# A change to a kernel

A Trainium2 kernel in raw Bass for eight cores. Each change is traced through the code before it is run; then its result is given, and at the end why.

## The inputs

From the reference program:

~~~python
D_MODEL = 1024
BATCH = 16
SEQ = 2048
DEPTH = 1
DEC_BATCH = 8
DEC_SEQ = 32
PAST_LEN = 1024
CHUNK = 64
PLE_DIM = 256
EPS = 1e-6
NEG_INF = -1e30
N_HEADS_A = 16
HEAD_DIM_A = 64
ATT_WIDTH = N_HEADS_A * HEAD_DIM_A
LEFT_CHUNKS = 8
ATT_PAST = LEFT_CHUNKS * CHUNK
BAND = ATT_PAST + CHUNK
REL_CLIP = 128
SSM_EXPAND = 2
D_INNER = SSM_EXPAND * D_MODEL
SSM_HEAD_DIM = 64
N_HEADS_S = D_INNER // SSM_HEAD_DIM
N_GROUPS = 4
HEADS_PER_GROUP = N_HEADS_S // N_GROUPS
D_STATE = 128
SSM_CONV = 4
CONV_DIM = D_INNER + 2 * N_GROUPS * D_STATE
D_FF = 3 * D_MODEL
FFN_CONV = 3
IN_SIZES = (ATT_WIDTH, ATT_WIDTH, ATT_WIDTH, D_INNER, CONV_DIM, N_HEADS_S, 2 * D_MODEL)
N_IN = 3 * ATT_WIDTH + D_INNER + CONV_DIM + N_HEADS_S + 2 * D_MODEL
def setup_inputs(seed: int = 0) -> dict:
    key = jax.random.key(seed)
    ks = jax.random.split(key, 40)
    f32 = jnp.float32
    def nrm(k, shape, s):
        return s * jax.random.normal(k, shape, f32)
    l_att = min(ATT_PAST, PAST_LEN)
    dt0 = jnp.exp(jax.random.uniform(ks[20], (DEPTH, N_HEADS_S), f32, math.log(1e-3), math.log(1e-1)))
    dt_bias = dt0 + jnp.log(-jnp.expm1(-dt0))
    a_log = jnp.log(jax.random.uniform(ks[21], (DEPTH, N_HEADS_S), f32, 1.0, 16.0))
    return {
        'x_prompt': nrm(ks[0], (BATCH, SEQ, D_MODEL), 1.0),
        'x_sample': nrm(ks[1], (DEC_BATCH, DEC_SEQ, D_MODEL), 1.0),
        'cache_k': nrm(ks[2], (DEPTH, DEC_BATCH, l_att, N_HEADS_A, HEAD_DIM_A), 1.0),
        'cache_v': nrm(ks[3], (DEPTH, DEC_BATCH, l_att, N_HEADS_A, HEAD_DIM_A), 1.0),
        'state_ssm': nrm(ks[4], (DEPTH, DEC_BATCH, N_HEADS_S, SSM_HEAD_DIM, D_STATE), 0.1),
        'state_conv_ssm': nrm(ks[5], (DEPTH, DEC_BATCH, SSM_CONV - 1, CONV_DIM), 1.0),
        'state_conv_ffn': nrm(ks[6], (DEPTH, DEC_BATCH, FFN_CONV - 1, 2 * D_FF), 1.0),
        'p_prompt': nrm(ks[7], (DEPTH, BATCH, SEQ, PLE_DIM), 1.0),
        'p_sample': nrm(ks[8], (DEPTH, DEC_BATCH, DEC_SEQ, PLE_DIM), 1.0),
        'g_mix': 1.0 + nrm(ks[9], (DEPTH, D_MODEL), 0.05),
        'w_in': nrm(ks[10], (DEPTH, D_MODEL, N_IN), D_MODEL ** -0.5),
        'b_gate': nrm(ks[11], (DEPTH, 2 * D_MODEL), 0.01),
        'g_q': 1.0 + nrm(ks[12], (DEPTH, HEAD_DIM_A), 0.05),
        'g_k': 1.0 + nrm(ks[13], (DEPTH, HEAD_DIM_A), 0.05),
        'rel_bias': nrm(ks[14], (DEPTH, N_HEADS_A, 2 * REL_CLIP + 1), 0.1),
        'conv_ssm_w': nrm(ks[15], (DEPTH, SSM_CONV, CONV_DIM), SSM_CONV ** -0.5),
        'conv_ssm_b': nrm(ks[16], (DEPTH, CONV_DIM), 0.01),
        'dt_bias': dt_bias,
        'a_log': a_log,
        'd_skip': 1.0 + nrm(ks[17], (DEPTH, N_HEADS_S), 0.1),
        'g_ssm': 1.0 + nrm(ks[18], (DEPTH, D_INNER), 0.05),
        'w_proj_a': nrm(ks[19], (DEPTH, ATT_WIDTH, D_MODEL), ATT_WIDTH ** -0.5),
        'w_proj_b': nrm(ks[22], (DEPTH, D_INNER, D_MODEL), D_INNER ** -0.5),
        'w_out': nrm(ks[23], (DEPTH, D_MODEL, D_MODEL), D_MODEL ** -0.5),
        'g_ffn': 1.0 + nrm(ks[24], (DEPTH, D_MODEL), 0.05),
        'w_up': nrm(ks[25], (DEPTH, D_MODEL, 2 * D_FF), D_MODEL ** -0.5),
        'ffn_conv_w': nrm(ks[26], (DEPTH, FFN_CONV, 2 * D_FF), FFN_CONV ** -0.5),
        'ffn_conv_b': nrm(ks[27], (DEPTH, 2 * D_FF), 0.01),
        'w_down': nrm(ks[28], (DEPTH, D_FF, D_MODEL), D_FF ** -0.5),
        'g_ple': 1.0 + nrm(ks[29], (DEPTH, D_MODEL), 0.05),
        'w_ple_gate': nrm(ks[30], (DEPTH, D_MODEL, D_MODEL), D_MODEL ** -0.5),
        'w_ple': nrm(ks[31], (DEPTH, PLE_DIM, D_MODEL), PLE_DIM ** -0.5),
    }
~~~

## The kernel

This version passes the check below. Parts that the changes do not touch are left out, as marked.

~~~python
import numpy as np
from contextlib import ExitStack
import concourse.bass as bass
import concourse.mybir as mybir
from concourse.bass_utils import run_bass_kernel_spmd
F32 = mybir.dt.float32
BF16 = mybir.dt.bfloat16
AF = mybir.ActivationFunctionType
ALU = mybir.AluOpType
AX = mybir.AxisListType
EPS = 1e-6
D = 1024
# ... lines 13 to 16 left out
for _name, _w in [('gmix', 8), ('gffn', 8), ('gple', 8), ('gq', 1), ('gk', 1), ('bgate', 16), ('cw', 96), ('cb', 24),
                  ('fw', 144), ('fb', 48), ('dtb', 32), ('alog', 32), ('dskip', 16), ('gssm', 16), ('ch', 16)]:
# ... lines 19 to 24 left out
    def at(self, t, u=0, back=0):
        return self.handle, self.step * max(0, t * self.per + u + 1 - back)
    def inc(self, t, u=0):
        assert self.count == t * self.per + u, (self.handle, self.count, t, u)
        self.count += 1
        return self.handle, self.step
class Tile:
    def __init__(self, t, kind, s, ti, NT):
        self.t, self.s, self.ti = t, s, ti
        self.sample = kind == 's'
        self.bs = 32 if self.sample else 128
        self.nb = 1 if self.sample else 4
        self.ncol = self.bs * self.nb
        self.first = self.sample or ti == 0
        self.last = self.sample or ti == NT - 1
        self.t0 = 0 if self.sample else ti * 512
# ... lines 41 to 45 left out
        else:
            groups = []
            for kbs in ([(-1,), (0,), (-4, 1), (-3, 2), (-2, 3)] if ti else [(0,), (1, 3), (2,)]):
                c, g = 0, []
                for kb in kbs:
                    q0, q1 = max(kb, 0), min(kb + 4, 3)
                    g.append((self.cur if kb >= 0 else 1 - self.cur, kb % 4, 128, q0, q1 - q0 + 1, c, kb - q0 + 4))
                    c += 128 * (q1 - q0 + 1)
                groups.append(g)
        for g in groups:
            near, far = [], []
            for (_, _, nk, q0, n, c, k) in g:
# ... lines 58 to 61 left out
                elif k == 3:
# ... lines 63 to 67 left out
def build(SEQ, NSEQ=2, SAMPLE=True):
# ... lines 69 to 110 left out
    W_V, W_Q, W_DT, W_X, W_Z = 0, 2, 6, (7, 8, 10, 11, 13, 15), (9, 12, 14, 16)
# ... lines 112 to 116 left out
    W_PB = len(plan)
# ... lines 118 to 129 left out
        for (wap, r0, nk, c0, ncol) in plan[j]:
# ... lines 131 to 141 left out
    for i, T in enumerate([T for T in tiles if T.last]):
        T.e = i
    NTILES = len(tiles)
    n = 0
    for T in tiles:
        T.ub = n
        n += 8 * T.nu
    stg_base, n = [], 0
    for T in tiles:
        if T.last:
            stg_base.append(n)
            n += 8 + 2 * T.nb
    with ExitStack() as st:
        def sb(name, shape, dt):
            return st.enter_context(nc.sbuf_tensor(name, list(shape), dt))
        def sig(name, per, step=1):
            return Sig(st.enter_context(nc.semaphore(name)), per, step)
        xt = sb("xt", [128, 4, D], F32)
        hTw = sb("hTw", [128, 8, 516], BF16)
        hT = hTw[:, :, 4:516]
# ... lines 162 to 174 left out
        uhalo = sb("uhalo", [128, 48, 2], F32)
        cst = sb("cst_sb", [128, NCST], F32)
        mk = sb("mk_sb", [128, 6, 128], BF16)
        identf = sb("identf", [128, 128], F32)
# ... lines 179 to 184 left out
        PS = st.enter_context(nc.psum_tensor("PS", [128, 4096], F32))
        def bank(i):
            return PS[:, i * 512:(i + 1) * 512]
        def bankb(i):
            return PS[:, i * 512:(i + 1) * 512].bitcast(BF16)
        def C(name, i=0, n=1):
            return cst[:, _off[name] + i:_off[name] + i + n]
# ... lines 192 to 195 left out
        aneg = C('alog', 0, 32)
# ... lines 197 to 202 left out
        def sc2(i):
            return PS[:, i * 1024:(i + 1) * 1024].rearrange("p (h c) -> p h c", h=2)
# ... lines 205 to 211 left out
        t1 = R1[:, :, :].rearrange("p c t -> p (c t)").bitcast(F32)[:, 0:4096].rearrange("p (c t) -> p c t", c=8)
# ... lines 213 to 228 left out
        yv = [scr_f(14336 + i * 2048, 512) for i in range(2)]
        sm = scr_f(18432, 512)
        def x_tm(T, b):
            return kTb[1 - T.cur][:, :, :].rearrange("p c t -> p (c t)")[:, (b % 2) * 2048:(b % 2 + 1) * 2048]
        def yg(T, b):
            return vb[1 - T.cur][:, :, :].rearrange("p b c -> p (b c)")[:, (b % 2) * 2048:(b % 2 + 1) * 2048]
        def dg(T):
            return vb[1 - T.cur][:, :, :].rearrange("p b c -> p (b c)")[:, 4096:4224]
        exo_all = sm[:, 0:384].rearrange("p (b c) -> p b c", c=96)
        a_hi_all = sm[:, 384:448].bitcast(BF16)
        a_lo_all = sm[:, 448:512].bitcast(BF16)
        ssy = ssb[:, 8:16]
        tmpB = [scr_f(i * 2048, 512) for i in range(2)]
        cac = [[scr_f(o, 512) for o in (4096 + k * 4096, 6144 + k * 4096, k * 2048)] for k in range(2)]
        gl = [scr_f(12288 + i * 2048, 512) for i in range(2)]
        pet = scr_b(16384, 1024).rearrange("p (c t) -> p c t", c=2)
        def cv2(i):
# ... lines 246 to 251 stand in the diff
        l_cst, l_mk, l_id, l_bx = (sig(n, 1, 16) for n in ("l_cst", "l_mk", "l_id", "l_bx"))
        l_hst, l_ck = (sig(n, 1, 16) for n in ("l_hst", "l_ck"))
        l_cv = sig("l_cv", 4, 16)
        l_w = [sig("l_w%d" % i, 1, 16) for i in range(NSLOT)]
        o_w = [sig("o_w%d" % i, 1, 16) for i in range(NSLOT)]
        l_x = [sig("l_x%d" % i, 1, 16) for i in range(4)]
        l_xr = [sig("l_xr%d" % i, 1, 16) for i in range(4)]
        o_y = [sig("o_y%d" % i, 1, 16) for i in range(4)]
        l_pe = sig("l_pe", 1, 16)
# ... lines 261 to 267 stand in the diff
        d_past = sig("d_past", 4)
        p_qk, a_qsq, p_qn, a_qln, a_qrs, d_qk = (sig(n, 16) for n in ("p_qk", "a_qsq", "p_qn", "a_qln", "a_qrs", "d_qk"))
        d_knf, p_kt, a_kst = (sig(n, 8) for n in ("d_knf", "p_kt", "a_kst"))
        p_v, a_v, d_vst = (sig(n, 8) for n in ("p_v", "a_v", "d_vst"))
        p_z, a_z = sig("p_z", 16), sig("a_z", 16)
        p_x, a_xc, d_xt, a_xs = sig("p_x", 24), sig("a_xc", 24), sig("d_xt", 72), sig("a_xs", 24)
        p_dt, d_dt = sig("p_dt", 1), sig("d_dt", 1)
        p_sc, a_ex, d_pt, p_pv = (sig(n, 1) for n in ("p_sc", "a_ex", "d_pt", "p_pv"))
        a_dln, a_drc, d_ya = (sig(n, 8) for n in ("a_dln", "a_drc", "d_ya"))
        a_dt, d_ac, p_cum, a_cum, d_spl, d_w2 = sig("a_dt", 3), sig("d_ac", 4), sig("p_cum", 2), sig("a_cum", 1), sig("d_spl", 10), sig("d_w2", 1)
        l_seg, l_sc = sig("l_seg", 16, 16), sig("l_sc", 8, 16)
        o_seg = sig("o_seg", 1, 16)
        p_cb, a_cb, p_xm, a_xm = sig("p_cb", 4), sig("a_cb", 4), sig("p_xm", 12), sig("a_xm", 12)
        p_seg, a_dec, d_xw, d_m, p_y, p_yo, p_st = (sig(n, 16) for n in ("p_seg", "a_dec", "d_xw", "d_m", "p_y", "p_yo", "p_st"))
        d_tm, d_yv, g_yg, g_hd, d_hs, a_hb = (sig(n, 16) for n in ("d_tm", "d_yv", "g_yg", "g_hd", "d_hs", "a_hb"))
# ... lines 283 to 289 stand in the diff
        def w_loads(i):
            return sum(len(plan[k]) if k < NPLAN else 1 for k in range(i % NSLOT, i + 1, NSLOT))
        def last_use(t, j):
            T = tiles[t]
            if j < W_Q:
                return p_v.at(t, (j + 1) * T.nb - 1)
            if j < W_DT:
                return p_qk.at(t, 4 * (j - W_Q) + 3)
            if j == W_DT:
                return p_dt.at(t)
            if j in W_X:
                return p_x.at(t, 4 * W_X.index(j) + 3)
            if j in W_Z:
                return p_z.at(t, (W_Z.index(j) + 1) * T.nb - 1)
            if j < W_PA:
                return p_g.at(t, 4 * (j - W_G) + 3)
            if j < W_PB:
                return p_pa.at(t, 4 * (j - W_PA) + 3)
# ... lines 308 to 311 left out
            if j < W_D:
                return p_u.at(t, 4 * (j - W_U) + 3)
# ... lines 314 to 317 left out
        def pe_program(pe):
            def mm_fm(out, slot, c, src, ncol, nk=8, koff=0, start=True, stop=True):
                ins = None
                for kc in range(nk):
                    ins = pe.matmul(out, lhsT=slot[:, kc, c * 128:(c + 1) * 128], rhs=src[:, koff + kc, 0:ncol],
                                    start=(start and kc == 0), stop=(stop and kc == nk - 1))
                return ins
            def mm_tm(out, slot, src, b, bs, nk=8, ncols=512, koff=0, start=True, stop=True):
                ins = None
                for kc in range(nk):
                    ins = pe.matmul(out, lhsT=src[:, koff + kc, b * 128: b * 128 + bs], rhs=slot[:, kc, 0:ncols],
                                    start=(start and kc == 0), stop=(stop and kc == nk - 1))
# ... lines 330 to 334 left out
            def rms_T(T, w, b):
# ... lines 336 to 339 left out
                for kc in range(8):
                    ins = pe.transpose(out=bankb(6 + b % 2)[:, kc * 128: kc * 128 + T.bs], in_=xnb[b % 2][0:T.bs, kc * 128:(kc + 1) * 128],
                                       identity=identb[0:T.bs, 0:T.bs])
                ins.then_inc(*p_xT.inc(T.t, u))
            def qk_norm(T, c):
# ... lines 345 to 348 left out
                if c >= 8 and T.last:
# ... lines 350 to 352 left out
                    for b in range(T.nb):
                        ins = pe.transpose(out=bank(4)[0:T.bs, b * 128:(b + 1) * 128], in_=knf[:, T.cols(b)], identity=identf[:, :])
                    ins.then_inc(*p_kt.inc(T.e, c - 8))
            def v_proj(T):
                nb = T.nb
                if T.t > 0 and tiles[T.t - 1].last:
                    pe.wait_ge(*a_end.at(tiles[T.t - 1].e, 5))
                for u in range(2 * nb):
                    blk, b = divmod(u, nb)
                    if b == 0:
                        slot = weights(T, W_V + blk)
                    if blk == 0:
                        pe.wait_ge(*d_hT.at(T.t, b))
                    if u >= 2:
                        pe.wait_ge(*a_v.at(T.t, u - 2))
                        if T.last:
                            pe.wait_ge(*d_vst.at(T.e, u - 2))
                    elif u == 1 and nb == 1:
                        pe.wait_ge(*a_v.at(T.t, 0))
                    mm_tm(bank(4 + u % 2)[0:T.bs, :], slot, hT, b, T.bs).then_inc(*p_v.inc(T.t, u))
            def qk(T):
                t, ncol = T.t, T.ncol
                for c in range(16):
                    if c % 4 == 0:
                        slot = weights(T, W_Q + c // 4)
                    if c == 0 and t > 0:
                        pe.wait_ge(*d_p.at(t - 1, 15))
                    elif c == 2:
                        pe.wait_ge(*a_v.at(t, 2 * T.nb - 1))
                        if T.last:
                            pe.wait_ge(*d_vst.at(T.e, 2 * T.nb - 1))
                    elif c >= 4:
                        pe.wait_ge(*d_qk.at(t, c - 4))
                    mm_fm(bank((0, 1, 5, 6)[c % 4])[:, 0:ncol], slot, c % 4, hT, ncol).then_inc(*p_qk.inc(t, c))
# ... lines 387 to 389 left out
            def z_unit(T, u):
                blk, b = divmod(u, T.nb)
                slot = weights(T, W_Z[blk])
                if u >= 2:
                    pe.wait_ge(*a_z.at(T.t, u - 2))
                mm_tm(bank(6 + u % 2)[0:T.bs, :], slot, hT, b, T.bs).then_inc(*p_z.inc(T.t, u))
            def dt_proj(T):
                slot, ins = weights(T, W_DT), None
                for b in range(T.nb):
                    ins = mm_tm(bank(3)[0:T.bs, 32 * b:32 * b + 32], slot, hT, b, T.bs, ncols=32)
                ins.then_inc(*p_dt.inc(T.t))
            def conv_half(T, pair, slot, c, width, half):
                t0, ins = 5 - width + 256 * half, None
                for kc in range(8):
                    ins = pe.matmul(cv2(pair)[:, half, 0:255 + width], lhsT=slot[:, kc, c * 128:(c + 1) * 128],
                                    rhs=hTw[:, kc, t0:t0 + 255 + width], start=(kc == 0), stop=(kc == 7))
                return ins
            def conv_sample(T, pair, slot, c, width, q0, row):
                pe.transpose(out=cv2(pair)[:, 0, 0:width - 1], in_=row, identity=identf[q0:q0 + width - 1, q0:q0 + width - 1])
                ins = None
                for kc in range(8):
                    ins = pe.matmul(cv2(pair)[:, 0, width - 1:width + 31], lhsT=slot[:, kc, c * 128:(c + 1) * 128], rhs=hTw[:, kc, 4:36],
                                    start=(kc == 0), stop=(kc == 7))
                return ins
            def x_proj(T):
# ... lines 415 to 417 left out
                if T.last:
# ... lines 419 to 421 left out
                for c in range(24):
                    slot = weights(T, W_X[c // 4])
                    if c >= 3:
                        pe.wait_ge(*d_xt.at(t, 3 * (c - 3) + 2))
                    if T.sample:
                        q0 = 32 * (c // 8)
                        conv_sample(T, c % 3, slot, c % 4, 4, q0, xt[q0:q0 + 3, 1, (c % 8) * 128:(c % 8 + 1) * 128]).then_inc(*p_x.inc(t, c))
                    else:
                        conv_half(T, c % 3, slot, c % 4, 4, 0)
                        conv_half(T, c % 3, slot, c % 4, 4, 1).then_inc(*p_x.inc(t, c))
                    for u in z_after(T, c):
                        z_unit(T, u)
            def scores(T, j):
# ... lines 435 to 440 left out
                for (sl, bk, nk, q0, n, c, k) in T.units[j % T.nu][0]:
                    for half in range(2):
                        p0 = half * 64
                        ins = pe.matmul(sc2(j % 2)[0:nk, half, c: c + n * nq], lhsT=kTb[sl][p0:p0 + 64, hp, bk * 128: bk * 128 + nk],
                                        rhs=qT[p0:p0 + 64, hp, q0 * 128: q0 * 128 + n * nq], start=True, stop=True, skip_group_check=True)
                ins.then_inc(*p_sc.inc(T.ub + j))
            def values(T, j):
# ... lines 448 to 451 left out
                elif first and hp == 1:
                    pe.wait_ge(*a_cum.at(T.t, 1 if T.sample else 0))
                    pe.wait_ge(*d_spl.at(T.t, 9))
                elif first and T.last and hp == 0:
                    pe.wait_ge(*a_kst.at(T.e, 7))
                ins = None
                for i, (sl, bk, nk, q0, n, c, k) in enumerate(T.units[j % T.nu][0]):
                    cols, w, start = slice(q0 * 128, q0 * 128 + n * nq), n * nq, first and i == 0
# ... lines 460 to 483 left out
            def ssd_sums(T):
# ... lines 485 to 496 left out
                pe.transpose(out=bank(7)[0:n, 128:128 + nt], in_=lnd[0:nt, 0:n], identity=identf[0:nt, 0:nt]).then_inc(*p_cum.inc(t, 1))
            def ssd_cb(T, b):
# ... lines 499 to 501 left out
                elif b > 0:
# ... lines 503 to 509 left out
            def ssd_x(T, b, k):
# ... lines 511 to 516 left out
                for i, c in enumerate(((16, 17, 18, 19, 0, 1, 2, 3), range(4, 12), range(12, 16))[k]):
                    ins = pe.transpose(out=bankb(4)[0:nt, i * 128:(i + 1) * 128], in_=R1[:, c, cb], identity=identb)
# ... lines 519 to 555 left out
            def ssd_yT(T, b, k):
                t, nt, nb = T.t, T.bs, T.nb
                bk = 4 + k if b == nb - 1 else 4
                if k == 0:
# ... lines 560 to 562 left out
                    elif b + 2 < nb:
# ... lines 564 to 566 left out
                elif b < nb - 1:
# ... lines 568 to 573 left out
            def gate(T, c):
                if c >= 2:
                    pe.wait_ge(*a_gt.at(T.t, c - 2))
                mm_fm(bank(2 + c % 2)[:, 0:T.ncol], weights(T, W_G + c // 4), c % 4, hT, T.ncol).then_inc(*p_g.inc(T.t, c))
            def proj_a(T, c):
# ... lines 579 to 581 left out
                elif c >= 2:
# ... lines 583 to 612 left out
            def merge(T):
                t, ncol, bs, nb = T.t, T.ncol, T.bs, T.nb
                pe.wait_ge(*d_yb.at(t, 4 * nb - 1))
                for c in range(8):
                    if c % 2 == 0:
                        slot = weights(T, W_PB + c // 2).rearrange("p k (h n) -> p (k h) n", h=2)
                    if c < 2:
                        pe.wait_ge(*d_pa.at(t, 6 + c))
                    else:
                        pe.wait_ge(*d_pb.at(t, 2 * (c - 2)))
                    ins = None
                    for kc in range(16):
                        ins = pe.matmul(bank(c % 2)[:, 0:ncol], lhsT=slot[:, kc, (c % 2) * 128:(c % 2 + 1) * 128], rhs=ybT[:, 0:nb, kc, 0:bs], start=(kc == 0), stop=(kc == 15))
                    ins.then_inc(*p_pb.inc(t, c))
                pe.wait_ge(*d_pb.at(t, 15))
                slots = [weights(T, W_O + half) for half in range(2)]
                for u in range(2 * nb):
                    b, half = divmod(u, 2)
                    if u >= 2:
                        pe.wait_ge(*d_o.at(t, u - 2))
                    mm_tm(bank(u % 2)[0:bs, :], slots[half], mT, b, bs).then_inc(*p_o.inc(t, u))
                    if half == 0 and b >= 2:
# ... lines 635 to 640 stand in the diff
                if T.sample:
                    pe.wait_ge(*l_uh.at(0, 2))
                    pe.wait_ge(*d_hT.at(t, 2 * nb - 1))
                else:
                    pe.wait_ge(*d_hT.at(t, nb + 1))
                for c in range(24):
                    if c % 2 == 0:
# ... lines 648 to 654 stand in the diff
                        if u >= 4:
# ... lines 656 to 666 stand in the diff
                        pe.wait_ge(*g_gu.at(t, 8 * kg + 7))
                        for b in range(nb):
                            if half == 1 and kg == 0:
                                pe.wait_ge(*d_d.at(t, b))
                            elif kg == 0 and b % 2 == 0:
                                pe.wait_ge(*d_ut.at(t, 2 * (44 + b // 2) + 1))
                            ins = mm_tm(bank(b)[0:bs, :], slot, R1, b, bs, koff=8 * kg, start=(kg == 0), stop=(kg == 2))
                            if kg == 2:
                                ins.then_inc(*p_d.inc(t, half * nb + b))
                            elif b == nb - 1:
                                ins.then_inc(*p_dk.inc(t, 2 * half + kg))
            def ple(T, N):
                t, bs, nb = T.t, T.bs, T.nb
                rms_T(T, 2, 0)
                pe.wait_ge(*l_pe.at(t))
                for u in range(2 * nb):
                    half, b = divmod(u, nb)
# ... lines 684 to 694 left out
                    elif u == 1 and nb == 1:
                        pe.wait_ge(*d_p.at(t, 0))
                    mm_tm(bank(bg)[0:bs, :], slotg, hT, b, bs)
                    mm_tm(bank(bg + 1)[0:bs, :], slotp[:, half], pet, b, bs, nk=2).then_inc(*p_p.inc(t, u))
                    if half == 1 and N is not None and b < N.nb:
                        rms_T(N, 0, b)
            def states_out(T):
                e = T.e
                pe.wait_ge(*d_p.at(T.t, 4 * T.nb - 1))
                for q in range(4):
                    ins = None
                    for k in range(4):
                        c = 4 * q + k
                        ins = pe.transpose(out=bank(q)[:, k * 128:(k + 1) * 128], in_=hst[:, c * 128:(c + 1) * 128], identity=identf[:, :])
                    ins.then_inc(*p_end.inc(e, q))
                pe.transpose(out=bank(4)[0:72, 0:128], in_=xhalo[:, :, :].rearrange("p c r -> p (c r)"), identity=identf[:, :]).then_inc(*p_end.inc(e, 4))
                pe.transpose(out=bank(5)[0:96, 0:128], in_=uhalo[:, :, :].rearrange("p c r -> p (c r)"), identity=identf[:, :]).then_inc(*p_end.inc(e, 5))
# ... lines 712 to 715 left out
            for T in tiles:
# ... lines 717 to 725 left out
                if T.last:
                    states_out(T)
        def act_program(act):
            def rms_A(T, w, b):
                t, u, bs = T.t, T.nb * (w - 1) + b, T.bs
                sc = ssb[:, 4 * (b % 2):4 * (b % 2) + 4]
                if w == 1:
                    act.wait_ge(*d_o.at(t, 2 * b + 1))
# ... lines 734 to 737 left out
                act.activation(out=junk[0:bs, :], in_=xt[0:bs, b, :], func=AF.Square, accum_out=sc[0:bs, 0:1]).then_inc(*a_sq.inc(t, u))
                act.wait_ge(*a_sq.at(t, u))
                act.activation(out=sc[0:bs, 1:2], in_=sc[0:bs, 0:1], func=AF.Ln, scale=1.0 / D, bias=EPS).then_inc(*a_rln.inc(t, u))
                act.wait_ge(*a_rln.at(t, u))
                act.activation(out=sc[0:bs, 2:3], in_=sc[0:bs, 1:2], func=AF.Exp, scale=-0.5).then_inc(*a_rms.inc(t, u))
# ... lines 743 to 747 left out
            def rms_rs(T):
                bs, nb = T.bs, T.nb
                act.wait_ge(*a_sq0.at(T.t, nb - 1))
                act.activation(out=ssb[0:bs, 20:20 + nb], in_=ssb[0:bs, 16:16 + nb], func=AF.Ln, scale=1.0 / D, bias=EPS).then_inc(*a_ln0.inc(T.t))
                act.wait_ge(*a_ln0.at(T.t))
                act.activation(out=ssb[0:bs, 24:24 + nb], in_=ssb[0:bs, 20:20 + nb], func=AF.Exp, scale=-0.5).then_inc(*a_rms0.inc(T.t))
# ... lines 754 to 757 left out
            def qk_B(T, c):
# ... lines 759 to 761 left out
                act.activation(out=rs[i][:, 0:ncol], in_=bank(2 + 5 * i)[:, 0:ncol], func=AF.Ln, scale=1.0 / 64, bias=EPS).then_inc(*a_qln.inc(t, c))
                act.wait_ge(*a_qln.at(t, c))
                act.activation(out=rs[i][:, 0:ncol], in_=rs[i][:, 0:ncol], func=AF.Exp, scale=-0.5).then_inc(*a_qrs.inc(t, c))
                if c >= 8 and T.last:
# ... lines 766 to 769 left out
                    act.activation(out=stg[0:T.bs, n % 2, 0:T.nb * 128], in_=bank(4)[0:T.bs, 0:T.nb * 128], func=AF.Copy).then_inc(*a_kst.inc(T.e, c - 8))
            def v_evac(T):
                for u in range(2 * T.nb):
                    blk, b = divmod(u, T.nb)
                    act.wait_ge(*p_v.at(T.t, u))
                    act.activation(out=vbh[T.cur][0:T.bs, b, 8 * blk:8 * blk + 8, 0:64], in_=bank(4 + u % 2)[0:T.bs, :].rearrange("p (h d) -> p h d", d=64), func=AF.Copy).then_inc(*a_v.inc(T.t, u))
# ... lines 776 to 782 left out
            def x_conv(T):
                t = T.t
                for c in range(24):
                    act.wait_ge(*p_x.at(t, c))
                    act.wait_ge(*a_xs.at(t, c, back=3))
                    act.activation(out=cv_out(T, cacc[c % 3]), in_=cv_in(T, c % 3, 0), func=AF.Identity, scale=C('cw', c * 4), bias=C('cb', c)).then_inc(*a_xc.inc(t, c))
# ... lines 789 to 793 left out
            def dt_in(T):
# ... lines 795 to 799 left out
                act.activation(out=dtv, in_=lnx[0:nt, 0:n], func=AF.Ln, bias=1.0).then_inc(*a_dt.inc(t, 1))
# ... lines 801 to 808 left out
            def att_den(T, m):
# ... lines 810 to 814 left out
                act.activation(out=rden[m % 2][:, 0:T.ncol], in_=rden[m % 2][:, 0:T.ncol], func=AF.Exp, scale=-1.0).then_inc(*a_drc.inc(T.t, m))
            def attention(T):
                dt_in(T)
                for j in range(8 * T.nu):
# ... lines 819 to 823 left out
                    if T.sample:
                        act.activation(out=pT[j % 3][:, :, 0:128], in_=sc2(j % 2)[:, :, 0:128], func=AF.Exp, scale=0.125)
                        act.activation(out=pT[j % 3][0:32, :, 128:160], in_=sc2(j % 2)[0:32, :, 128:160], func=AF.Exp, scale=0.125).then_inc(*a_ex.inc(u))
                    else:
                        act.activation(out=pT[j % 3][:, :, 0:w], in_=sc2(j % 2)[:, :, 0:w], func=AF.Exp, scale=0.125).then_inc(*a_ex.inc(u))
# ... lines 829 to 836 left out
            def ssd_cb(T, b):
# ... lines 838 to 841 left out
                act.activation(out=cbm[b % 2][0:nt, :].rearrange("p (g i) -> p g i", g=4)[:, :, 0:nt],
                               in_=bank(4)[0:nt, :].rearrange("p (g i) -> p g i", g=4)[:, :, 0:nt], func=AF.Copy).then_inc(*a_cb.inc(t, b))
            def ssd_x(T, b, k):
# ... lines 845 to 849 left out
                if k == 0:
                    act.activation(out=bm_tm[b % 2][0:nt, :], in_=bankb(4)[0:nt, 0:512], func=AF.Copy)
                    act.activation(out=x[0:nt, 0:512], in_=bankb(4)[0:nt, 512:1024], func=AF.Copy).then_inc(*a_xm.inc(t, u))
                elif k == 1:
                    act.activation(out=x[0:nt, 512:1536], in_=bankb(4)[0:nt, :], func=AF.Copy).then_inc(*a_xm.inc(t, u))
                else:
                    act.activation(out=x[0:nt, 1536:2048], in_=bankb(4)[0:nt, 0:512], func=AF.Copy).then_inc(*a_xm.inc(t, u))
# ... lines 857 to 862 left out
            def ssd_hb(T, u):
# ... lines 864 to 866 left out
                act.activation(out=hbf[:, g * 512:(g + 1) * 512], in_=hst[:, g * 512:(g + 1) * 512], func=AF.Copy).then_inc(*a_hb.inc(T.t, u))
            def gate(T, c):
                th = stg[:, c % 2, 0:T.ncol]
                act.wait_ge(*p_g.at(T.t, c))
                if c == 0 and T.last:
# ... lines 872 to 875 left out
                act.activation(out=th, in_=bank(2 + c % 2)[:, 0:T.ncol], func=AF.Tanh, scale=0.5, bias=C('bgate', c)).then_inc(*a_gt.inc(T.t, c))
                act.wait_ge(*a_gt.at(T.t, c))
                act.activation(out=gates[:, c, 0:T.ncol], in_=th, func=AF.Copy, scale=0.5, bias=0.5).then_inc(*a_g.inc(T.t, c))
            def ssd_norm(T, b):
# ... lines 880 to 888 left out
                act.activation(out=sc[:, 1:2], in_=sc[:, 0:1], func=AF.Ln, scale=1.0 / 2048, bias=EPS).then_inc(*a_ssy.inc(t, 2 * b))
                act.wait_ge(*a_ssy.at(t, 2 * b))
                act.activation(out=sc[:, 2:3], in_=sc[:, 1:2], func=AF.Exp, scale=-0.5).then_inc(*a_ssy.inc(t, 2 * b + 1))
# ... lines 892 to 910 left out
                        ssd_x(T, b + 1, 2)
                    if g == 1 and b > 0:
                        ssd_norm(T, b - 1)
                    for c in range(4 * u // nb, 4 * (u + 1) // nb):
                        gate(T, c)
                ssd_norm(T, nb - 1)
                ssd_hb(T, 4 * nb - 1)
            def merge(T):
                for b in range(T.nb):
                    rms_A(T, 1, b)
            def gelu(T, c):
                act.wait_ge(*d_ut.at(T.t, 4 * c + 3))
                if c >= 2:
                    act.wait_ge(*g_gu.at(T.t, c - 2))
                act.activation(out=gl[c % 2][:, 0:T.ncol], in_=cac[0][c % 3][:, 0:T.ncol], func=AF.Gelu_apprx_tanh).then_inc(*a_gl.inc(T.t, c))
            def ffn(T):
                t = T.t
# ... lines 928 to 937 stand in the diff
                for b in range(T.nb):
                    rms_A(T, 2, b)
            def ple(T, N):
                for u in range(2 * T.nb):
                    b, i = u % T.nb, (u % T.nb) % 2
                    act.wait_ge(*p_p.at(T.t, u))
                    if u >= 2:
                        act.wait_ge(*d_p.at(T.t, 2 * (u - 2) + 1))
                    elif u == 1 and T.nb == 1:
                        act.wait_ge(*d_p.at(T.t, 1))
                    act.activation(out=sgt[i][0:T.bs, :], in_=bank(2 * i)[0:T.bs, :], func=AF.Sigmoid).then_inc(*a_p.inc(T.t, u))
                    if N is not None:
                        if u < N.nb:
                            rms_sq(N, u)
                        if u == 3:
                            rms_rs(N)
            def states_out(T):
                e = T.e
                for q in range(6):
                    w, rows = (512, 128) if q < 4 else (128, 72 if q == 4 else 96)
                    act.wait_ge(*p_end.at(e, q))
                    act.activation(out=est[0:rows, q * 512:q * 512 + w], in_=bank(q)[0:rows, 0:w], func=AF.Copy).then_inc(*a_end.inc(e, q))
# ... lines 960 to 966 left out
            for T in tiles:
                if T.sample:
                    act.wait_ge(*l_hst.at(0))
                    act.activation(out=hbf[:], in_=hst[:], func=AF.Copy).then_inc(*a_init.inc(0))
# ... lines 971 to 982 left out
                if T.last:
                    states_out(T)
        def dve_program(dve):
            def rms_A(T, w, b):
# ... lines 987 to 991 left out
                else:
                    sc = ssb[:, 4 * (b % 2):4 * (b % 2) + 4]
                    dve.wait_ge(*a_rms.at(t, u - T.nb))
                    dve.tensor_scalar(out=xnb[b % 2][0:bs, :], in0=xt[0:bs, b, :], scalar1=sc[0:bs, 2:3], scalar2=None, op0=ALU.mult).then_inc(*d_xn.inc(t, u))
            def rms_B(T, w, b):
# ... lines 997 to 999 left out
                if w < 2 and b == 0 and not T.sample:
                    dve.wait_ge(*d_past.at(t, 2 * w, back=1))
                    if w == 0 and T.first:
                        dve.wait_ge(*d_p0.at(T.s))
                    dve.tensor_copy(out=hTw[:, :, old[w]], in_=past[:, :, 4 * w:4 * w + 3 - w]).then_inc(*d_past.inc(t, 2 * w))
                dve.tensor_tensor(out=hT[:, :, b * 128: b * 128 + bs], in0=bankb(6 + b % 2).rearrange("p (k t) -> p k t", k=8)[:, :, 0:bs],
                                  in1=C(('gmix', 'gffn', 'gple')[w], 0, 8).unsqueeze(2).to_broadcast([128, 8, bs]), op=ALU.mult).then_inc(*d_hT.inc(t, u))
# ... lines 1007 to 1010 left out
            def qk(T, c):
                t, ncol, i = T.t, T.ncol, c % 2
                src, g = bank((0, 1, 5, 6)[c % 4])[:, 0:ncol], C('gk' if c >= 8 else 'gq')
                dst = qT[:, c, 0:ncol] if c < 8 else kTb[T.cur][:, c - 8, 0:ncol]
                dve.wait_ge(*a_qrs.at(t, c))
                if c == 0 and t > 0 and tiles[t - 1].last:
                    dve.wait_ge(*o_end.at(tiles[t - 1].e, 5))
                if c >= 8 and T.last:
# ... lines 1019 to 1029 left out
            def x_conv(T):
# ... lines 1031 to 1034 left out
                dve.tensor_tensor(out=dtr[0:T.bs, 0:T.nb, :], in0=bank(3)[0:T.bs, 0:32 * T.nb].rearrange("p (b c) -> p b c", c=32),
                                  in1=C('dtb', 0, 32)[0:T.bs, :].unsqueeze(1).to_broadcast([T.bs, T.nb, 32]), op=ALU.add).then_inc(*d_dt.inc(t))
                for c in range(24):
                    dve.wait_ge(*a_xc.at(t, c))
                    if T.last:
                        dve.tensor_copy(out=xhalo[:, c, :], in_=cv2(c % 3)[:, 0 if T.sample else 1, n:n + 3])
                    for k in range(3):
                        if k:
                            dve.wait_ge(*d_xt.at(t, 3 * c + k - 1))
                        dve.scalar_tensor_tensor(out=cv_out(T, cacc[c % 3]), in0=cv_in(T, c % 3, k + 1), scalar=C('cw', c * 4 + k + 1),
                                                 in1=cv_out(T, cacc[c % 3]), op0=ALU.mult, op1=ALU.add).then_inc(*d_xt.inc(t, 3 * c + k))
            def att_p(T, j):
# ... lines 1047 to 1051 left out
                for (c, w, e0, nk) in T.units[j % T.nu][1]:
                    pv = p[0:nk, :, c:c + w]
                    ins = dve.tensor_tensor(out=pv, in0=pv, in1=Et[0:nk, 2 * hp:2 * hp + 2, e0:e0 + w], op=ALU.mult)
# ... lines 1055 to 1139 left out
            def ssd_yb(T, b, k):
# ... lines 1141 to 1143 left out
                dve.tensor_tensor(out=ybT[:, b, 4 * k:4 * k + 4, 0:nt], in0=bank(bk).rearrange("p (k t) -> p k t", k=4)[:, :, 0:nt],
                                  in1=C('gssm', 4 * k, 4).unsqueeze(2).to_broadcast([128, 4, nt]), op=ALU.mult).then_inc(*d_yb.inc(t, 4 * b + k))
            def proj_a(T, c):
                dve.wait_ge(*p_pa.at(T.t, c))
                dve.wait_ge(*a_g.at(T.t, c))
                dve.tensor_tensor(out=t1[:, c, 0:T.ncol], in0=bank(c % 2)[:, 0:T.ncol], in1=gates[:, c, 0:T.ncol], op=ALU.mult).then_inc(*d_pa.inc(T.t, c))
# ... lines 1150 to 1168 left out
            def merge(T):
                t, ncol, bs, nb = T.t, T.ncol, T.bs, T.nb
                dve.wait_ge(*a_g.at(t, 15))
                for c in range(8):
                    dve.wait_ge(*p_pb.at(t, c))
                    if c >= 2:
                        dve.wait_ge(*d_pb.at(t, 2 * (c - 2) + 1))
                    dve.tensor_tensor(out=tmpB[c % 2][:, 0:ncol], in0=bank(c % 2)[:, 0:ncol], in1=gates[:, 8 + c, 0:ncol], op=ALU.mult).then_inc(*d_pb.inc(t, 2 * c))
                    dve.wait_ge(*d_pb.at(t, 2 * c))
                    dve.tensor_tensor(out=mT[:, c, 0:ncol], in0=t1[:, c, 0:ncol], in1=tmpB[c % 2][:, 0:ncol], op=ALU.add).then_inc(*d_pb.inc(t, 2 * c + 1))
                for u in range(2 * nb):
                    b, half = divmod(u, 2)
                    dve.wait_ge(*p_o.at(t, u))
                    if half == 0:
                        dve.wait_ge(*l_x[b].at(t))
                    xs = xt[0:bs, b, half * 512:(half + 1) * 512]
                    dve.tensor_tensor(out=xs, in0=xs, in1=bank(u % 2)[0:bs, :], op=ALU.add).then_inc(*d_o.inc(t, u))
                    if half == 0 and b >= 1:
                        rms_A(T, 1, b - 1)
                    if half == 1 and b >= 2:
                        rms_B(T, 1, b - 2)
                if nb > 1:
                    rms_B(T, 1, nb - 2)
# ... lines 1192 to 1208 stand in the diff
                    dve.wait_ge(*p_d.at(t, u))
                    xs = xt[0:bs, b, half * 512:(half + 1) * 512]
                    dve.tensor_tensor(out=xs, in0=xs, in1=bank(b)[0:bs, :], op=ALU.add).then_inc(*d_d.inc(t, u))
                    if half == 1:
                        if b >= 2:
                            rms_B(T, 2, b - 2)
                        rms_A(T, 2, b)
                for b in range(max(0, nb - 2), nb):
                    rms_B(T, 2, b)
            def ple(T, N):
                t, bs, nb = T.t, T.bs, T.nb
                for u in range(2 * nb):
                    half, b = divmod(u, nb)
                    i = b % 2
                    dve.wait_ge(*a_p.at(t, u))
                    dve.tensor_tensor(out=sgt[i][0:bs, :], in0=sgt[i][0:bs, :], in1=bank(2 * i + 1)[0:bs, :], op=ALU.mult).then_inc(*d_p.inc(t, 2 * u))
                    dve.wait_ge(*d_p.at(t, 2 * u))
                    xs = xt[0:bs, b, half * 512:(half + 1) * 512]
                    dve.tensor_tensor(out=xs, in0=xs, in1=sgt[i][0:bs, :], op=ALU.add).then_inc(*d_p.inc(t, 2 * u + 1))
                    if N is not None:
# ... lines 1229 to 1234 left out
            def first_norm(T, b0):
                if T.first and not T.sample:
                    dve.memset(past[:], 0.0).then_inc(*d_p0.inc(T.s))
# ... lines 1238 to 1241 left out
            dve.tensor_tensor(out=tmpE, in0=tmpE, in1=C('ch', 0, 16).unsqueeze(2).to_broadcast([128, 16, 256]), op=ALU.subtract).then_inc(*d_const.inc(0, 0))
            dve.wait_ge(*a_const.at(0, 0))
            dve.memset(Et[64:128, :, 0:64], 0.0).then_inc(*d_const.inc(0, 1))
            dve.wait_ge(*a_const.at(0, 1))
            dve.tensor_scalar(out=aneg, in0=aneg, scalar1=-1.0, scalar2=None, op0=ALU.mult).then_inc(*d_const.inc(0, 2))
            dve.tensor_scalar(out=C('bgate', 0, 16), in0=C('bgate', 0, 16), scalar1=0.5, scalar2=None, op0=ALU.mult).then_inc(*d_const.inc(0, 3))
            dve.wait_ge(*l_mk.at(0))
            dve.tensor_tensor(out=dskT[:], in0=identb.unsqueeze(1).to_broadcast([128, 16, 128]), in1=C('dskip', 0, 16).unsqueeze(2).to_broadcast([128, 16, 128]),
                              op=ALU.mult).then_inc(*d_const.inc(0, 4))
            dve.wait_ge(*d_const.at(0, 3))
            first_norm(tiles[0], 0)
            for b in range(4):
                rms_B(tiles[0], 0, b)
                if b < 2:
                    rms_A(tiles[0], 0, b + 2)
            for T in tiles:
                if T.first and not T.sample:
                    if T.s > 0:
# ... lines 1260 to 1265 stand in the diff
                    qk(T, c)
                x_conv(T)
                attention(T)
                ssd(T)
                merge(T)
                ffn(T)
                ple(T, tiles[T.t + 1] if T.t + 1 < NTILES else None)
        def pool_program(pool):
            issued = [0]
            def load_weights(T, upto):
                while issued[0] < min(T.t * NPLAN + upto, NTILES * NPLAN):
                    i = issued[0]
                    issued[0] += 1
                    (t, j), s = divmod(i, NPLAN), i % NSLOT
                    if i >= NSLOT:
                        pool.wait_ge(*last_use((i - NSLOT) // NPLAN, (i - NSLOT) % NPLAN))
                        if i - NSLOT < NPLAN:
# ... lines 1283 to 1291 left out
            def ssd_hd(T, u):
                g = u % 4
                hv = hst[:, g * 512:(g + 1) * 512].rearrange("p (h d) -> p h d", h=8)
                if u == 0:
                    pool.wait_ge(*a_cum.at(T.t, 1 if T.sample else 0))
                    if T.sample:
                        pool.wait_ge(*l_hst.at(0))
                        pool.wait_ge(*a_init.at(0))
                    elif T.first:
                        pool.wait_ge(*d_init.at(T.s, 0))
# ... lines 1302 to 1309 left out
            def geglu(T, c):
                pool.wait_ge(*a_gl.at(T.t, c))
                pool.wait_ge(*d_ut.at(T.t, 4 * c + 3))
                pool.tensor_tensor(out=R1[:, c, 0:T.ncol], in0=gl[c % 2][:, 0:T.ncol], in1=cac[1][c % 3][:, 0:T.ncol], op=ALU.mult).then_inc(*g_gu.inc(T.t, c))
# ... lines 1314 to 1317 left out
            for T in tiles:
# ... lines 1319 to 1333 left out
                else:
                    pool.dma_start(out=pet[:], in_=ppT[T.s, :, T.t0:T.t0 + 512].rearrange("(c p) t -> p c t", p=128)).then_inc(*l_pe.inc(T.t))
# ... lines 1336 to 1342 left out
        def sp_program(sp):
            def x_load(T, b):
                if T.sample:
                    if b == 0:
                        sp.dma_start(out=xt[0:32, 0, :], in_=xsm).then_inc(*l_x[0].inc(T.t))
                else:
                    sp.dma_start(out=xt[:, b, :], in_=xp[T.s, T.t0 + b * 128: T.t0 + (b + 1) * 128, :]).then_inc(*l_x[b].inc(T.t))
            def xr_load(T, b):
                if T.sample:
                    sp.dma_start(out=xr[0:32, 0, :], in_=xsm).then_inc(*l_xr[0].inc(T.t))
                else:
                    sp.dma_start(out=xr[:, b, :], in_=xp[T.s, T.t0 + b * 128: T.t0 + (b + 1) * 128, :]).then_inc(*l_xr[b].inc(T.t))
# ... lines 1355 to 1385 left out
            def y_store(T, N):
                if N is not None:
# ... lines 1388 to 1390 left out
                if T.sample:
                    sp.wait_ge(*d_p.at(T.t, 3))
                    sp.dma_start(out=ysm, in_=xt[0:32, 0, :]).then_inc(*o_y[0].inc(T.t))
                    return
                for b in range(4):
                    sp.wait_ge(*d_p.at(T.t, 2 * (4 + b) + 1))
                    sp.dma_start(out=yp[T.s, T.t0 + b * 128: T.t0 + (b + 1) * 128, :], in_=xt[:, b, :]).then_inc(*o_y[b].inc(T.t))
                if N is not None:
# ... lines 1399 to 1401 left out
            def states_store(T):
                sd, cd, fd = (ssms[0], cssms[0], cffns[0]) if T.sample else (ssmp[T.s], cssmp[T.s], cffnp[T.s])
                for q in range(6):
# ... lines 1405 to 1407 left out
                    elif q == 4:
# ... lines 1409 to 1413 left out
            sp.dma_start(out=identf[:], in_=mk_d[:, 0:128]).then_inc(*l_id.inc(0))
# ... lines 1415 to 1419 left out
            for T in tiles:
                if T.sample:
# ... lines 1422 to 1425 left out
                    for i in range(3):
                        sp.dma_start(out=xt[32 * i:32 * i + 3, 1, :], in_=st_conv[:, 1024 * i:1024 * (i + 1)]).then_inc(*l_xh.inc(0, i))
                        sp.dma_start(out=xt[32 * i:32 * i + 2, 2:4, :], in_=st_ffn[:, 2048 * i:2048 * (i + 1)].rearrange("p (a c) -> p a c", a=2)).then_inc(*l_uh.inc(0, i))
                if T.t == 0:
                    spill(0, W_DT)
                if T.last:
# ... lines 1432 to 1438 left out
                if T.last:
# ... lines 1440 to 1452 left out
def _consts(g_mix, g_ffn, g_ple, g_q, g_k, b_gate, conv_ssm_w, conv_ssm_b, ffn_conv_w, ffn_conv_b, dt_bias, a_log, d_skip, g_ssm, rel_bias):
# ... lines 1454 to 1465 left out
    fw = np.asarray(ffn_conv_w, np.float32)
    cst[:, _off['fw']:_off['fw'] + 144] = fw.T.reshape(48, 128, 3).transpose(1, 0, 2).reshape(128, 144)
    cst[:, _off['fb']:_off['fb'] + 48] = fm(ffn_conv_b, 48)
# ... lines 1469 to 1473 left out
    cst[:, _off['ch']:_off['ch'] + 16] = tab[:, 256][None, :]
# ... lines 1475 to 1541 left out
~~~

## The check

Each version is built for the chip and then run in the instruction-level simulator with its race detector on. The run must end, and the outputs must be finite and agree with the reference within bounds. A version can fail by a data race, a semaphore race, a deadlock, NaN or inf, wrong values, a read of memory that it has not written, or a refusal by the build. The simulator fills memory that was never written with NaN and refuses most reads of bytes that still belong to an earlier tile.

## Change 1, to the kernel above

~~~diff
--- before.py
+++ after.py
@@ -246,6 +246,9 @@
             return PS[:, i * 1024:(i + 1) * 1024].rearrange("p (h c) -> p h c", h=2)
         def cv_in(T, i, k):
             return cv2(i)[:, 0, k:k + 32] if T.sample else cv2(i)[:, :, k:k + 256]
+        def fcv(T, i, k, n=None):
+            o = (2 * i + 1) * 512 - 2 + k
+            return PS[:, o:o + (T.ncol if n is None else n)]
         def cv_out(T, buf):
             return buf[:, 0:32] if T.sample else buf.rearrange("p (h t) -> p h t", h=2)
         sgt = [scr_f(8192 + i * 2048, 512) for i in range(2)]
@@ -261,7 +264,7 @@
         o_st = [sig("o_st%d" % i, 1, 16) for i in range(2)]
         l_xh, l_uh = sig("l_xh", 3, 16), sig("l_uh", 3, 16)
         d_const, a_const = sig("d_const", 5), sig("a_const", 2)
-        d_init, d_p0, a_init = sig("d_init", 2), sig("d_p0", 1), sig("a_init", 1)
+        d_init, d_p0, a_init = sig("d_init", 3), sig("d_p0", 1), sig("a_init", 1)
         a_sq0, a_ln0, a_rms0 = sig("a_sq0", 4), sig("a_ln0", 1), sig("a_rms0", 1)
         a_sq, a_rln, a_rms = (sig(n, 8) for n in ("a_sq", "a_rln", "a_rms"))
         d_xn, p_xT, d_hT = (sig(n, 12) for n in ("d_xn", "p_xT", "d_hT"))
@@ -283,7 +286,8 @@
         a_ss, a_ssy, d_dg, p_ybT, d_yb = sig("a_ss", 4), sig("a_ssy", 8), sig("d_dg", 4), sig("p_ybT", 16), sig("d_yb", 16)
         p_g, a_gt, a_g, p_pa, d_pa, p_pb, d_pb = (sig(n, k) for n, k in (("p_g", 16), ("a_gt", 16), ("a_g", 16), ("p_pa", 8), ("d_pa", 8), ("p_pb", 8), ("d_pb", 16)))
         p_o, d_o = sig("p_o", 8), sig("d_o", 8)
-        p_u, a_uc, d_ut, a_gl, g_gu = sig("p_u", 48), sig("a_uc", 48), sig("d_ut", 96), sig("a_gl", 24), sig("g_gu", 24)
+        p_u, a_uh, a_uc, d_ut, a_gl, g_gu = sig("p_u", 48), sig("a_uh", 48), sig("a_uc", 48), sig("d_ut", 96), sig("a_gl", 24), sig("g_gu", 24)
+        a_uo = sig("a_uo", 48)
         p_d, p_dk, d_d = sig("p_d", 8), sig("p_dk", 4), sig("d_d", 8)
         p_p, a_p, d_p = sig("p_p", 8), sig("a_p", 8), sig("d_p", 16)
         p_end, a_end, o_end = sig("p_end", 6), sig("a_end", 6), sig("o_end", 6, 16)
@@ -635,6 +639,11 @@
                         rms_T(T, 1, b - 2)
                 for b in range(max(0, nb - 2), nb):
                     rms_T(T, 1, b)
+            def ffn_cols(T, pair, slot, c, t0, t1):
+                ins = None
+                for kc in range(8):
+                    ins = pe.matmul(fcv(T, pair, 2 + t0, t1 - t0), lhsT=slot[:, kc, c * 128:(c + 1) * 128], rhs=hT[:, kc, t0:t1], start=(kc == 0), stop=(kc == 7))
+                return ins
             def ffn(T):
                 t, ncol, bs, nb = T.t, T.ncol, T.bs, T.nb
                 pe.wait_ge(*d_o.at(t, 2 * nb - 1))
@@ -648,7 +657,7 @@
                         slot = weights(T, W_U + c // 2).rearrange("p k (h n) -> p (k h) n", h=2)
                     if c == 0 and not T.sample:
                         for u in range(4):
-                            conv_half(T, u, slot[:, 8 * (u % 2):8 * (u % 2) + 8, :], u // 2, 3, 0)
+                            ffn_cols(T, u, slot[:, 8 * (u % 2):8 * (u % 2) + 8, :], u // 2, 0, 256)
                         pe.wait_ge(*d_hT.at(t, 2 * nb - 1))
                     for k in range(2):
                         u, ch = 2 * c + k, 24 * k + c
@@ -656,11 +665,8 @@
                             pe.wait_ge(*d_ut.at(t, 2 * (u - 4) + 1))
                         if T.sample:
                             q0 = 32 * (ch // 16)
-                            conv_sample(T, u % 4, slot[:, 8 * k:8 * k + 8, :], c % 2, 3, q0, xt[q0:q0 + 2, 2 + ch % 16 // 8, (ch % 8) * 128:(ch % 8 + 1) * 128]).then_inc(*p_u.inc(t, u))
-                        else:
-                            if u >= 4:
-                                conv_half(T, u % 4, slot[:, 8 * k:8 * k + 8, :], c % 2, 3, 0)
-                            conv_half(T, u % 4, slot[:, 8 * k:8 * k + 8, :], c % 2, 3, 1).then_inc(*p_u.inc(t, u))
+                            pe.transpose(out=fcv(T, u % 4, 0, 2), in_=xt[q0:q0 + 2, 2 + ch % 16 // 8, (ch % 8) * 128:(ch % 8 + 1) * 128], identity=identf[q0:q0 + 2, q0:q0 + 2])
+                        ffn_cols(T, u % 4, slot[:, 8 * k:8 * k + 8, :], c % 2, 256 if u < 4 and not T.sample else 0, ncol).then_inc(*p_u.inc(t, u))
                 for half in range(2):
                     for kg in range(3):
                         slot = weights(T, W_D + 3 * half + kg)
@@ -928,10 +934,19 @@
                 for c in range(24):
                     for k in range(2):
                         u, ch = 2 * c + k, 24 * k + c
+                        if not T.sample:
+                            if u >= 4:
+                                act.wait_ge(*d_ut.at(t, 2 * (u - 4) + 1))
+                            elif u == 0:
+                                act.wait_ge(*d_o.at(t, 2 * T.nb - 1))
+                            act.activation(out=fcv(T, u % 4, 0, 2), in_=uhalo[:, ch, :], func=AF.Copy).then_inc(*a_uh.inc(t, u))
                         act.wait_ge(*p_u.at(t, u))
+                        if not T.sample:
+                            act.wait_ge(*a_uh.at(t, u))
                         if c >= 3:
                             act.wait_ge(*g_gu.at(t, c - 3))
-                        act.activation(out=cv_out(T, cac[k][c % 3]), in_=cv_in(T, u % 4, 0), func=AF.Identity, scale=C('fw', ch * 3), bias=C('fb', ch)).then_inc(*a_uc.inc(t, u))
+                        act.activation(out=cac[k][c % 3][:, 0:T.ncol], in_=fcv(T, u % 4, 0), func=AF.Identity, scale=C('fw', ch * 3), bias=C('fb', ch)).then_inc(*a_uc.inc(t, u))
+                        act.activation(out=uhalo[:, ch, :], in_=fcv(T, u % 4, T.ncol, 2), func=AF.Copy).then_inc(*a_uo.inc(t, u))
                     if c >= 1:
                         gelu(T, c - 1)
                 gelu(T, 23)
@@ -1192,17 +1207,16 @@
                 rms_A(T, 1, nb - 1)
                 rms_B(T, 1, nb - 1)
             def ffn(T):
-                t, bs, nb, n = T.t, T.bs, T.nb, 32 if T.sample else 256
+                t, bs, nb = T.t, T.bs, T.nb
                 for c in range(24):
                     for k in range(2):
-                        u, ch, acc = 2 * c + k, 24 * k + c, cv_out(T, cac[k][c % 3])
+                        u, ch, acc = 2 * c + k, 24 * k + c, cac[k][c % 3][:, 0:T.ncol]
                         dve.wait_ge(*a_uc.at(t, u))
-                        if T.last:
-                            dve.tensor_copy(out=uhalo[:, ch, :], in_=cv2(u % 4)[:, 0 if T.sample else 1, n:n + 2])
+                        dve.wait_ge(*a_uo.at(t, u))
                         for tap in range(1, 3):
                             if tap == 2:
                                 dve.wait_ge(*d_ut.at(t, 2 * u))
-                            dve.scalar_tensor_tensor(out=acc, in0=cv_in(T, u % 4, tap), scalar=C('fw', ch * 3 + tap),
+                            dve.scalar_tensor_tensor(out=acc, in0=fcv(T, u % 4, tap), scalar=C('fw', ch * 3 + tap),
                                                      in1=acc, op0=ALU.mult, op1=ALU.add).then_inc(*d_ut.inc(t, 2 * u + tap - 1))
                 for u in range(2 * nb):
                     half, b = divmod(u, nb)
@@ -1260,6 +1274,7 @@
                         dve.wait_ge(*a_end.at(T.s - 1, 5))
                     dve.memset(hst[:], 0.0).then_inc(*d_init.inc(T.s, 0))
                     dve.memset(hbf[:], 0.0).then_inc(*d_init.inc(T.s, 1))
+                    dve.memset(uhalo[:], 0.0).then_inc(*d_init.inc(T.s, 2))
                 if T.last:
                     v_out(T)
                 for c in range(16):
~~~

### Trace

1. The diff, hunk by hunk.
 - New `fcv(T, i, k, n)`: a flat view of `PS` starting at column `(2*i+1)*512 - 2 + k`.
 - `d_init` grows from 2 to 3 per sequence.
 - New `a_uh` and `a_uo`, 48 per tile each.
 - PE: `ffn_cols` replaces the FFN's use of `conv_half` and `conv_sample`; outputs start at `fcv(T, pair, 2 + t0)`.
 - PE lead-in at `c == 0`: four early half units now go through `ffn_cols(..., 0, 256)`.
 - PE steady part: the sample transposes its two halo columns, then one `ffn_cols` increments `p_u`.
 - ACT: writes the halo from `uhalo` into PSUM, evaluates tap 0 over the flat view, then saves the new halo.
 - DVE ffn: the `T.last` copy of `uhalo` is gone, a wait on `a_uo` is added, and the taps read `fcv`.
 - DVE at a sequence start: `memset(uhalo)`.

2. `fcv` by numbers. For i=0, k=0 the start is column 510, so the halo is in bank 0 columns 510..511 and the data begins at 512, bank 1 column 0. For i=3 the halo is at 3582..3583 (bank 6) and the data at 3584..4095 (bank 7). A matmul with t0=0, t1=512 covers exactly one bank, 2i+1; the last read, k=2 with 512 columns, ends at 4095. Does an operand spanning two banks break a rule? Matmul outputs stay inside one bank. The ACT and DVE reads at k=0 and k=1 cross from bank 2i to 2i+1, and the Trainium skill's page of advanced engine details says TRN2 allows reading several PSUM banks with one instruction. Legal and in bounds.

3. `d_init`. The three memsets increment indices 0, 1, 2 in that order, matching `inc`'s assertion. The printed `d_init.at(T.s, 0)` scales with the new per value. Closed for the printed uses.

4. PE lead-in, four-block prompt tile, nb=4. The old call `conv_half(T, u, ..., 0)` wrote `cv2(pair)[:, 0, ...]`, that is banks 0, 2, 4, 6. The new `ffn_cols(T, u, ..., 0, 256)` writes `fcv(T, u, 2, 256)`: for u=0 bank 1, u=1 bank 3, u=2 bank 5, u=3 bank 7, columns 0..255. Who used those banks last?
 - Banks 0 and 1: `p_o`/`d_o` of merge. PE has `pe.wait_ge(*d_o.at(t, 2 * nb - 1))`, so bank 1 is free.
 - Banks 6 and 7: `rms_T(T, 1, b)` transposes into `bankb(6 + b % 2)`. b=2 goes to bank 6 and b=3 to bank 7. Each fills bf16 columns up to kc*128+128 = 1024, the whole 2 KiB bank.

5. Which wait shows that bank 7 has been read? The reader is `rms_B(T, 1, 3)` on DVE: `in0=bankb(6 + b % 2)...`, ending in `d_hT.inc(t, u)`. The index for w=1 is nb+b, as the waits `nb + 1` and `2 * nb - 1` fit, so block 3 is index 7. Before the lead-in PE waits `d_hT.at(t, nb + 1)`, index 5, which is block 1. The wait for index 7, `pe.wait_ge(*d_hT.at(t, 2 * nb - 1))`, stands after the four `ffn_cols` calls.

6. Could the order come in another way? DVE's tail of merge is `rms_B(T, 1, nb - 2)`, `rms_A(T, 1, nb - 1)`, `rms_B(T, 1, nb - 1)`. PE's transpose of block 3 consumes `xnb` from `rms_A(T, 1, 3)`, which DVE runs after `rms_B(T, 1, 2)`. So a PE that has transposed block 3 follows the read of bank 6. That covered the old target, bank 6. It says nothing about bank 7: `rms_B(T, 1, 3)` can only read after `p_xT` of block 3, and PE proceeds into the lead-in once it has issued those transposes. The remaining PE waits there are `d_o`, `d_hT` index 5 and those of `weights(T, W_U)`. `last_use` returns only earlier PE progress for a slot's load, and a load of the first up-projection slot has no printed link to the last `rms_B`. Some of `last_use` and `weights` is left out, but an up-projection load waiting on block 3's norm is not among the printed cases.

7. Hence PE's u=3 matmul into bank 7, columns 0..255, is unordered with DVE's read of all of bank 7. PE runs 24 matmuls of 256 columns for u=0..2 first, so the read may well win in time, yet no semaphore orders it. The skill's PSUM page also says that a TensorE write and a VectorE read of the same bank and quadrant at once raise a collision, with no hardware arbitration. Each prompt tile has this pair.

8. ACT's halo writes. u=0 writes bank 0, columns 510..511, after `d_o.at(t, 7)`: merge's reads there are done. Does u=3, bank 6, meet block 2's transposes? ACT first passes `act.wait_ge(*p_u.at(t, 0))`, and PE increments `p_u` 0 only after `d_hT` index 7. Closed. For u=4, the write to bank 0 waits `d_ut.at(t, 1)`, the last tap of u=0; u=47 waits `d_ut.at(t, 87)`. No later PE FFN write enters an even bank on prompt tiles.

9. Halo values. `uhalo[:, ch, :]` is zeroed by DVE at a sequence start; ACT's wait on `d_o` follows that memset through DVE's queue. The save reads `fcv(T, u % 4, T.ncol, 2)`, columns 510..511 of bank 2i+1, the last two tokens. The overwrite follows the read of the old halo through `a_uh`. DVE waits `a_uo` before the taps, so `d_ut` also shows ACT's save finished; PE's reuse for u+4 waits `d_ut`, middle trip u=24 waiting on index 41. The next tile's `d_o` follows those. Values are right.

10. Sample. The transpose puts a [128, 2] fp32 result in bank 2i and the data fills 32 columns of bank 2i+1; `p_u` is on the last matmul and PE completes matmuls in order. ACT skips `a_uh` on both the producing and the waiting side, and no printed wait uses it elsewhere. The sample waits for all `d_hT` before any FFN matmul, so the bank 7 problem is confined to prompt tiles.

11. Tail. Down-projection banks 0..3 wait `d_ut.at(t, 89)` and `d_ut.at(t, 91)`, the last taps of u=44 and u=45, with pairs 0 and 1 in banks 0..3. Closed.

12. Weighing. The halo scheme, operands, counts and values hold. The fault is the lead-in moved from even to odd banks: u=3 now lands in bank 7 while block 3's transposed norm is still to be read, with the guarding wait placed after it. The forecast is a data race on PSUM bank 7 in the first prompt tile; wrong values would be only a schedule-dependent consequence.

Verdict before the run: it fails with a data race (chance of passing: 5 in 100).

### Result

The version failed with a data race.

~~~text
PsumBankConflict: PSUM bank conflict (core 0): PE WRITE(PS) and the earlier DVE READ(PS) both use PSUM bank 7, partitions 0-31, and nothing orders them: the earlier instruction is DVE instruction #304 and engine PE is only synchronized with DVE instructions through #303.
Prior Instruction I-39418 : DVE TensorTensor out=[dt.bfloat16@hTw_set+388:[[4128, 128], [516, 8], [1, 128]]] in=[dt.bfloat16@PS_set+7168:[[8192, 128], [1, 1024]], dt.float32@cst_sb_set+8:[[466, 128], [1, 8], [0, 128]]] op=AluOpType.mult  update:S[d_hT]++1
Current Instruction I-2384 :  PE Matmult out=[dt.float32@PS_set+3584:[[4096, 128], [1, 256]]] in=[dt.bfloat16@hTw_set+4:[[4128, 128], [1, 256]], dt.bfloat16@wsl2_set+2176:[[4096, 128], [1, 128]]] start_tensor_calc=True stop_tensor_calc=False tile_size=(128, 128) tile_position=(0, 0) 
~~~

## Trying a fix

Steps 5 to 7 found it: DVE #304, reading bf16 PS+7168 into hTw+388, is block 3's `rms_B`; PE's write at PS+3584 is lead-in u=3, both bank 7. Only u=3 must follow `d_hT` index 7; moving the wait would delay u=0..2 needlessly.

~~~diff
--- before.py
+++ after.py
@@ -657,5 +657,5 @@
                         slot = weights(T, W_U + c // 2).rearrange("p k (h n) -> p (k h) n", h=2)
                     if c == 0 and not T.sample:
-                        for u in range(4):
+                        for u in range(3):
                             ffn_cols(T, u, slot[:, 8 * (u % 2):8 * (u % 2) + 8, :], u // 2, 0, 256)
                         pe.wait_ge(*d_hT.at(t, 2 * nb - 1))
@@ -667,5 +667,5 @@
                             q0 = 32 * (ch // 16)
                             pe.transpose(out=fcv(T, u % 4, 0, 2), in_=xt[q0:q0 + 2, 2 + ch % 16 // 8, (ch % 8) * 128:(ch % 8 + 1) * 128], identity=identf[q0:q0 + 2, q0:q0 + 2])
-                        ffn_cols(T, u % 4, slot[:, 8 * k:8 * k + 8, :], c % 2, 256 if u < 4 and not T.sample else 0, ncol).then_inc(*p_u.inc(t, u))
+                        ffn_cols(T, u % 4, slot[:, 8 * k:8 * k + 8, :], c % 2, 256 if u < 3 and not T.sample else 0, ncol).then_inc(*p_u.inc(t, u))
                 for half in range(2):
                     for kg in range(3):
~~~

PE now touches bank 7 only after `d_hT` index 7, and u=3 computes all 512 columns in one call, so no column is missing. Banks 1, 3 and 5 were released through `d_o`, the gates and `d_yb`, all earlier in DVE's order. Every `p_u` count stays. The remaining risk is a second fault in the halo handling or a left-out line that the first stop hid; the printed waits order both, so passing is likely. Chance of passing: 88 in 100.

The patched version passed the check.

The run confirms that the patch orders the pair and cures the race in the simulator; neither version was run on a chip. It gives up one overlap, the early first half of u=3; u=0..2 stay early. "PE now touches bank 7 only after `d_hT` index 7" is too wide: `rms_T` transposes block 3 into `bankb(6 + b % 2)`, bank 7, before that index. "The printed waits order both" cannot vouch for a left-out line.

## Why change 1 failed

The deciding rule, as the message shows, is that a TensorE write and an earlier VectorE read of one PSUM bank and quadrant are reported when nothing orders them; the Trainium skill's PSUM page says that the two at once raise a collision without arbitration. Before the change the fourth early unit wrote bank 6, `cv2(3)[:, 0]`, whose reader `rms_B(T, 1, 2)` precedes `rms_A(T, 1, 3)` on DVE. A chip would be harmed if the write came during the read or before it; how often is not known.

The trace in hindsight. Steps 4 to 7 decided it and hold. Step 8 is false where it says "No later PE FFN write enters an even bank on prompt tiles": the down-projection writes `bank(b)` for b=0..3, so banks 0 and 2; step 11 covers these with its waits, 89 and 91. Step 6 leaned partly on the left-out lines of `rms_T`, `last_use` and `weights`; the message's synchronization only through #303 settles that no hidden wait covered the read. The patched version keeps `fcv`, the halo writes and the halo saves as the change has them, so its pass bears out the two-bank reads and the halo values in the simulator. No second fault showed.

To carry over. When a change of layout moves a matmul that is issued early to another PSUM bank, recheck which wait before it covers the last reader of the new bank, since the chain that freed the old bank may stop one block short.
